# A change to a kernel

A Trainium2 kernel in Tile. Each change is traced through the code before it is run; then its result is given, and at the end why.

## The inputs

From the reference program:

~~~python
D_MODEL = 1024
BATCH = 1
SEQ = 256
DEPTH = 2
PLE_DIM = 256
N_MIXERS = 2
D_FF = 2816
FFN_HALF = 0.5
MLA_HEADS = 16
MLA_Q_RANK = 512
MLA_KV_RANK = 256
MLA_NOPE = 64
MLA_ROPE = 32
MLA_V = 64
ROPE_THETA = 10000.0
FOX_HEADS = 16
FOX_HEAD_DIM = 64
Q_BLOCK = 128
EPS = 1e-6
N_MLA_LAYERS = (DEPTH + N_MIXERS - 1) // N_MIXERS
N_FOX_LAYERS = DEPTH // N_MIXERS
DEPTH_2 = 1
CHUNK = 64
CONV_A_GROUPS = 8
CONV_A_GROUP_DIM = D_MODEL // 16
CONV_A_DIM = CONV_A_GROUPS * CONV_A_GROUP_DIM
CONV_A_WIDTH = 3
DN_HEADS = 4
DN_HEAD_DIM = D_MODEL // 8
DN_DIM = DN_HEADS * DN_HEAD_DIM
DN_CONV_WIDTH = 4
MIX_DIM = CONV_A_DIM + DN_DIM
IN_PROJ_DIM = 3 * CONV_A_DIM + 4 * DN_DIM + 2 * DN_HEADS
N_GROUPS = 4
EXPERTS_PER_GROUP = 8
N_EXPERTS = N_GROUPS * EXPERTS_PER_GROUP
TOP_K = 2
EXPERT_FF = D_MODEL // 2
MOE_BLOCK = 128
_drawn_inputs = setup_inputs
def setup_inputs(seed=0):
    out = dict(first_inputs(seed))
    for name, value in second_inputs(seed + 1).items():
        if name != "x":
            out[name + "_2"] = value
    return out
def setup_inputs(seed=0):
    import zlib
    import numpy as np
    out = dict(_drawn_inputs(seed))
    spreads = {}
    factors = {'dn_norm_g_2': 3.085, 'conv_a_norm_g_2': 2.703, 'ffn_norm_g_2': 2.696}
    for name, (base, spread) in spreads.items():
        noise = np.random.default_rng([zlib.crc32(name.encode()), seed]).standard_normal(out[name].shape)
        drawn = base * np.exp(spread * noise) if base else spread * noise
        out[name] = __import__('jax').numpy.asarray(drawn.astype(out[name].dtype))
    for name, factor in factors.items():
        out[name] = (out[name] * factor).astype(out[name].dtype)
    return out
~~~

## The kernel

This version passes the check below. Parts that the changes do not touch are left out, as marked.

~~~python
from contextlib import ExitStack
import numpy as np
import concourse.bass as bass
import concourse.tile as tile
from concourse import mybir
F32 = mybir.dt.float32
F32R = mybir.dt.float32r
BF16 = mybir.dt.bfloat16
I32 = mybir.dt.int32
AF = mybir.ActivationFunctionType
ALU = mybir.AluOpType
AX = mybir.AxisListType
PSUM = bass.MemoryType.PSUM
P = 128
T = 256
KD = 8
NFF = 22
EPS = 1e-6
CAP = 64
NWS = 4
SQP, KMP = 4, 2
MORE = (4, 3, 2, 1, 3, 4)
MLA = "l q0 k0 s n0 q1 k1 t0 S0 q2 S1 n1 t1 k2 V0 n2 S2 S3 q3 V1 k3 t2 V2 S4 e e V3 n3 o0 S5 t3 V4 V5 S6 o1 S7 e V6 e V7 o2 o3"
# ... lines 24 to 30 stand in the diff
    ("ffn1_0", 8), ("ffn1_1", 8), ("mix_0", 8), ("mix_1", 8), ("ffn2_0", 8), ("ffn2_1", 8),
    ("ple_0", 8), ("ple_1", 8), ("mix2", 8), ("ffn2nd", 8),
    ("qlat", 4), ("kvlat", 2), ("mlaq", 1), ("mlak", 1), ("foxq", 1), ("foxk", 1),
    ("conva", 12), ("convag", 4), ("dnconv", 48), ("dng", 1), ("final", 8),
]
_RV = [("qrope", 32), ("krope", 32), ("bf", 16), ("dt", 4), ("alog", 4), ("invf", 16)]
_CV = [("ident", 128), ("ones", 128), ("triu", 128), ("tris", 128),
       ("iota", CAP), ("rev", 8), ("rev4", 4)]
_C2 = [("ninf", 128), ("pinf", 128), ("lv0", 128), ("lvt", 6 * 128)]
_SW = [("kpe", 32), ("fox", 16), ("ba", 8), ("rt", 36)]
def _offs(cols):
    d, o = {}, 0
    for n, w in cols:
        d[n] = (o, w)
        o += w
    return d, o
GV, NGV = _offs(_GV)
RV, NRV = _offs(_RV)
CV, NCV = _offs(_CV)
C2, NC2 = _offs(_C2)
SW, NSW = _offs(_SW)
SHAPE = {"in": (8, 256), "out": (2, 1024), "proj": (2, 1024), "gate": (8, 256), "z": (8, 256), "uq": (4, 384),
         "ukv": (4, 512), "qkv": (8, 256), "wo": (4, 512)}
def stream_plan():
    s = []
    half = NFF // 2
    for l in range(2):
        for f in ("ffn1", "mixer", "ffn2", "ple"):
            if f.startswith("ffn"):
                for j in range(half):
                    s += [(f, l, "in", 2 * j), (f, l, "in", 2 * j + 1)]
                    if j >= 2:
                        s.append((f, l, "out", j - 2))
                s += [(f, l, "out", half - 2), (f, l, "out", half - 1)]
            elif f == "ple":
                s += [("ple", l, "gate", i) for i in range(4)]
            elif l == 0:
                s += [("mla", 0, "z", i) for i in range(3)]
                for a in MLA.split():
                    if a[0] in "qo":
                        s.append(("mla", 0, "uq" if a[0] == "q" else "wo", int(a[1])))
                    elif a in ("k0", "k2"):
                        s.append(("mla", 0, "ukv", int(a[1]) // 2))
                    elif a == "e" and ("ple", 0, "proj", 0) not in s:
                        s.append(("ple", 0, "proj", 0))
            else:
                for a in FOX.split():
                    if a[0] in "qkv":
                        s.append(("fox", 0, "qkv", 3 * int(a[1]) + "qkv".index(a[0])))
                    elif a[0] == "o":
                        s.append(("fox", 0, "wo", int(a[1])))
                    elif a == "e" and ("ple", 1, "proj", 0) not in s:
                        s.append(("ple", 1, "proj", 0))
    s += [("blk2", 0, n, i) for n in ("dk", "dq", "dv", "ah", "ac", "ab", "dz") for i in range(2)]
    s += [("blk2", 0, "wo", i) for i in range(4)]
    return s
class Chunk:
    def __init__(self, parts, nk, cols):
        self.parts, self.half, self.cols = parts, nk // len(parts), cols
    def _get(self, k, which):
        j = k % self.half
        return self.parts[k // self.half][which][:, j * self.cols:(j + 1) * self.cols]
    def hi(self, k):
        return self._get(k, 0)
    def lo(self, k):
        return self._get(k, 1)
class Pairs:
    def __init__(self, hi, lo):
        self.h, self.l = hi, lo
# ... lines 100 to 114 left out
class Builder:
# ... lines 116 to 120 left out
        self.pp = ep(tc.tile_pool(name="pp", bufs=1, space=PSUM))
# ... lines 122 to 131 left out
    def use(self, rings):
        self.order = [p for p, n in rings for _ in range(n)]
        self.at = -1
    def raw(self):
        self.at += 1
        return self.order[self.at % len(self.order)].tile([P, 2048], F32, tag="raw", name=self.nm("raw"))
# ... lines 138 to 141 left out
        self.ws = ep(tc.tile_pool(name="ws", bufs=NWS))
# ... lines 143 to 147 left out
    def ps(self):
        return self.pp.tile([P, 512], F32, tag="b", name=self.nm("pb"), bufs=2)
    def psf(self):
        return self.pp.tile([P, 512], F32, tag="f", name=self.nm("pf"), bufs=2)
    def ps2(self):
        return self.pp.tile([P, 2, 512], F32, tag="a", name=self.nm("pa"), bufs=2)
# ... lines 154 to 174 left out
    def more_consts(self):
# ... lines 176 to 179 left out
        raw = self.raw()
        o, wd = SW["rt"]
        nc.scalar.dma_start(raw[:, :KD * wd + P], self.ins["smallw"][:, KD * o:])
        nc.vector.tensor_copy(self.maskb, raw[:, KD * wd:KD * wd + P])
        self.rw = cp.tile([P, KD, wd], F32, name="rw")
        o, w_ = GV["ffn2nd"]
        nc.vector.tensor_mul(self.rw, raw[:, :KD * wd].rearrange("p (k c) -> p k c", k=KD), bc_last(self.gv[:, o:o + w_], wd))
    def load_small(self, pool, n):
        o, wd = SW[n]
        raw = pool.tile([P, KD, wd], F32, name=f"sw_{n}")
        self.nc.scalar.dma_start(raw, self.ins["smallw"][:, KD * o:KD * (o + wd)].rearrange("p (k c) -> p k c", k=KD))
        self.sw = [pool.tile([P, KD, wd], F32R, name=f"sw{x}_{n}") for x in "hl"]
# ... lines 192 to 202 left out
        raw, n, nk, cols = self.fetch(*key)
# ... lines 204 to 218 left out
    def part(self, key, s, r):
        nc, n = self.nc, r.shape[1]
        hi = self.ws.tile([P, 1024], F32R, tag="whi", name=self.nm("whi"))
        lo = self.ws.tile([P, 1024], F32R, tag="wlo", name=self.nm("wlo"))
        nc.scalar.copy(hi[:, :n], r)
# ... lines 224 to 237 left out
    def split(self, hi, lo, src, gain=None):
        nc = self.nc
        if gain is None:
            nc.scalar.copy(hi, src)
# ... lines 242 to 245 left out
    def tri(self, out, a, b, first, last, skip=False):
        nc = self.nc
        kw = dict(skip_group_check=skip)
        nc.tensor.matmul(out, a[0], b[0], start=first, stop=False, **kw)
        nc.tensor.matmul(out, a[0], b[1], start=False, stop=False, **kw)
        nc.tensor.matmul(out, a[1], b[0], start=False, stop=last, **kw)
    def rsqrt(self, pool, src, inv, tag, mult=None):
# ... lines 253 to 256 left out
        nc.vector.tensor_scalar(m, src, inv, EPS, ALU.mult, ALU.add)
        nc.vector.tensor_single_scalar(u.bitcast(I32), m.bitcast(I32), 1, ALU.logical_shift_right)
        nc.vector.tensor_scalar(r.bitcast(I32), u.bitcast(I32), -1, 0x5F3759DF, ALU.mult, ALU.add)
        for _ in range(3):
            nc.vector.tensor_mul(u, r, r)
            nc.vector.scalar_tensor_tensor(u, u, -0.5, m, ALU.mult, ALU.mult)
            nc.vector.scalar_tensor_tensor(r, u, 1.5, r, ALU.add, ALU.mult)
# ... lines 264 to 268 left out
    def xtiles(self):
        hi = [self.xp.tile([P, T], F32R, tag=f"xh{i}", name=self.nm("xh")) for i in range(KD)]
        lo = [self.xp.tile([P, T], F32R, tag=f"xl{i}", name=self.nm("xl")) for i in range(KD)]
        return Tiles(hi, lo)
    def prep(self, gname):
        X = self.xtiles()
        for k in range(KD):
            self.split(X.hi(k), X.lo(k), self.h[k // 2][:, k % 2], self.g(gname, k))
        return X
    def stats(self, bc=True):
# ... lines 279 to 292 left out
        pb = self.ps()
        for t in range(2):
            self.tok_bc(pb[:, t * P:(t + 1) * P], rT[:, t:t + 1])
        rB = self.sp.tile([P, T], F32, tag="rB", name=self.nm("rB"))
        nc.scalar.copy(rB, pb[:, :T])
        return rB, rT
    def tok_rstd(self, ss, inv):
        nc = self.nc
        pt = self.ps()
        for i, a in enumerate(ss):
# ... lines 303 to 306 left out
    def proj(self, jobs, nk, outer=False):
        if outer:
            for k in range(nk):
                for out, a, b, opens in jobs:
                    self.tri(out, a(k), b(k), k == 0 and opens, k == nk - 1, skip=True)
        else:
            for out, a, b, _ in jobs:
                for k in range(nk):
                    self.tri(out, a(k), b(k), k == 0, k == nk - 1)
    def ws_jobs(self, out, w, X, k0=0, cols=(0, 1), opens=True):
        jobs = []
        for n, s in enumerate(cols):
            c = slice(s * P, (s + 1) * P)
            jobs.append((out[:, n * T:(n + 1) * T], lambda k, c=c: (w.hi(k)[:, c], w.lo(k)[:, c]),
                         lambda k: (X.hi(k0 + k), X.lo(k0 + k)), opens and n == 0))
        return jobs
    def xs_job(self, out, w, X, t, c=None, k0=0, wk0=0, opens=True):
        ts = slice(t * P, (t + 1) * P)
        c = slice(None) if c is None else c
        return (out, lambda k: (X.hi(k0 + k)[:, ts], X.lo(k0 + k)[:, ts]),
                lambda k: (w.hi(wk0 + k)[:, c], w.lo(wk0 + k)[:, c]), opens)
    def small(self, n, X, meanwhile=lambda: None):
# ... lines 329 to 331 left out
        for k in range(KD):
            self.tri(pf, (hi[:, k], lo[:, k]), (X.hi(k), X.lo(k)), k == 0, k == KD - 1)
        f = self.sp.tile([P, T], F32, tag="smf", name=self.nm("smf"), bufs=1)[:wd]
        self.nc.scalar.copy(f, pf)
# ... lines 336 to 340 left out
    def add_h(self, i, ps, scale=1.0):
# ... lines 342 to 344 left out
        else:
            self.nc.vector.scalar_tensor_tensor(h, ps, scale, h, ALU.mult, ALU.add)
    def ffn(self, f, l):
        with self.tc.tile_pool(name="fp", bufs=2) as fp:
            self.ffn_(fp, f, l)
    def ffn_(self, fp, f, l):
        nc = self.nc
        X, rB = self.prep(f"{f}_{l}"), None
# ... lines 353 to 355 left out
        def out_pair(j):
# ... lines 357 to 359 left out
            order = [(d, s) for d in range(KD) for s in range(2)] if last else [(d, s) for s in range(2) for d in range(KD)]
            for d, s in order:
                c = slice(d * P, (d + 1) * P)
                ts = slice(s * T, (s + 1) * T)
                self.tri(acc[d // 2][:, (d % 2) * T:(d % 2 + 1) * T], (w.hi(s)[:, c], w.lo(s)[:, c]),
                         (ahi[:, ts], alo[:, ts]), j == 0 and s == 0 and d % 2 == 0, last and s == 1, skip=True)
                if last and s == 1 and d % 2 == 1:
                    self.add_h(d // 2, acc[d // 2], 0.5)
        for j in range(half):
            pgu = self.ps2()
            for s in range(2):
                w = self.w(f, l, "in", 2 * j + s)
                jobs = []
                for q in range(2):
                    jobs += self.ws_jobs(pgu[:, q, s * T:(s + 1) * T], w, X, cols=(q,))
                self.proj(jobs, KD, outer=j + s == 0)
                if j + s == 0:
                    rB, _ = self.stats()
# ... lines 378 to 390 left out
        raw = self.raw()
# ... lines 392 to 397 left out
    def ple_proj(self, l):
        raw = self.fetch("ple", l, "proj", 0)[0]
        for s in range(2):
            w = Chunk([self.part(("ple", l, "proj", 0), s, raw[:, s * 1024:(s + 1) * 1024])], 2, 512)
            for i in range(2):
                o = self.psf()
                self.proj(self.ws_jobs(o, w, self.XP, cols=(2 * i, 2 * i + 1)), 2)
                self.nc.scalar.copy(self.pps[:, 2 * s + i], o)
                yield
    def ple(self, l):
        with self.tc.tile_pool(name="fp", bufs=2) as fp:
            self.ple_(fp, l)
    def ple_(self, fp, l):
        nc, pps = self.nc, self.pps
        X = self.prep(f"ple_{l}")
        for i in range(4):
            o = self.psf()
            self.proj(self.ws_jobs(o, self.w("ple", l, "gate", i), X), KD, outer=i == 0)
            if i == 0:
                rB, _ = self.stats()
# ... lines 418 to 422 left out
    def attn_qk(self, pool, q, aug=None, scale=None):
# ... lines 424 to 443 left out
        for t, (a, b) in enumerate(span):
            nc.vector.tensor_reduce(mx[:, t], S[:, :, a:b], AX.X, ALU.max)
# ... lines 446 to 450 left out
        for j in range(2):
            for t, (a, b) in enumerate(span):
# ... lines 453 to 455 left out
        for j in range(2):
            for t, (a, b) in enumerate(span):
                nc.vector.tensor_scalar(p[:, j, a:b], p[:, j, a:b], rs[:, t, j:j + 1], None, ALU.mult)
        return p
    def attn_pv(self, pool, p, v, o):
        nc = self.nc
        pT = pool.tile([P, 2, 3 * P], F32, tag="pT", name=self.nm("pT"))
        for j in range(2):
# ... lines 464 to 466 left out
            if j == 0:
                nc.scalar.copy(pT[:, j], pt[:, :3 * P])
# ... lines 469 to 476 left out
    def attn_run(self, order, key, l, parts, O):
        proj, probs = self.ple_proj(l), {}
        for a in order.split():
# ... lines 480 to 486 left out
            elif a[0] == "e":
                next(proj)
            else:
                parts[a[0]](*([n] if a[1:] else []))
    def wo(self, key, X, hf, dh):
        w = self.w(key, 0, "wo", 2 * hf + dh)
        for i in range(2):
            o = self.psf()
            self.proj(self.ws_jobs(o, w, X, k0=4 * hf, cols=(2 * i, 2 * i + 1)), 4)
            self.add_h(2 * dh + i, o)
    def rope(self, pool, x, nh):
        nc = self.nc
        t = [pool.tile([P, 2, nh, 16], F32, tag=f"ro{nh}_{i}", name=self.nm("ro")) for i in range(4)]
        cb, sb = [a.rearrange("p t (o f) -> p t o f", o=1).broadcast_to([P, 2, nh, 16]) for a in (self.cos, self.sin)]
        x1, x2 = x[:, :, :, 0:16], x[:, :, :, 16:32]
        nc.vector.tensor_mul(t[0], x1, cb)
        nc.vector.tensor_mul(t[1], x2, sb)
        nc.vector.tensor_mul(t[2], x1, sb)
        nc.vector.tensor_mul(t[3], x2, cb)
        nc.vector.tensor_sub(x1, t[0], t[1])
        nc.vector.tensor_add(x2, t[2], t[3])
    def angles(self):
# ... lines 509 to 522 left out
        for nme, shift in (("sin", 0.0), ("cos", 0.25)):
            k = cp.tile([P, 2, 16], F32, name=f"k_{nme}")
            y = cp.tile([P, 2, 16], F32, name=f"y_{nme}")
            nc.vector.tensor_scalar(k, ang, 1.0 / two_pi, shift, ALU.mult, ALU.add)
            nc.vector.tensor_scalar(k, k, 12582912.0, None, ALU.add)
            nc.vector.tensor_scalar(k, k, -12582912.0, None, ALU.add)
            src = ang
            for c in parts:
                nc.vector.scalar_tensor_tensor(y, k, -c, src, ALU.mult, ALU.add)
                src = y
            if shift:
                nc.vector.tensor_scalar(y, y, float(np.pi / 2), None, ALU.add)
# ... lines 535 to 538 left out
    def mla(self):
        nc, tc = self.nc, self.tc
        with tc.tile_pool(name="mla", bufs=2) as mp, tc.tile_pool(name="mla1", bufs=1) as m1:
            X = self.prep("mix_0")
# ... lines 543 to 545 left out
            for i in range(3):
                if i == ZK:
                    pk = self.small("kpe", X)
                self.proj(self.ws_jobs(zs[i], self.w("mla", 0, "z", i), X), KD, outer=i == 0)
                if i == 0:
                    _, rT = self.stats(bc=False)
            if ZK > 2:
                pk = self.small("kpe", X)
# ... lines 554 to 565 left out
            def latent_norms():
# ... lines 567 to 571 left out
                for i, a in enumerate((sq[:, 0], sq[:, 4])):
# ... lines 573 to 590 left out
            G = {}
# ... lines 592 to 613 left out
            def norms(g):
# ... lines 615 to 625 left out
                nc.vector.tensor_reduce(ss[:, 0], sq1, AX.X, ALU.add)
                nc.vector.tensor_reduce(ss[:, 1], sq2, AX.X, ALU.add)
# ... lines 628 to 643 left out
                    d = mp.tile([96, 4, T], F32, tag=gn + "T", name=self.nm(gn))
# ... lines 645 to 667 left out
    def fox(self):
        nc, tc = self.nc, self.tc
        with tc.tile_pool(name="fox", bufs=2) as mp, tc.tile_pool(name="fox1", bufs=1) as m1, \
                tc.tile_pool(name="foxd", bufs=1, space=bass.MemoryType.DRAM) as dp:
            X, rT = self.prep("mix_1"), None
# ... lines 673 to 676 left out
            def decay():
                pf = self.small("fox", X)
                f = m1.tile([P, 2, 16], F32, name="ff")
                fa = m1.tile([P, 2, 16], F32, name="ffa")
                for t in range(2):
                    nc.vector.scalar_tensor_tensor(f[:, t], pf[:, t], rT[:, t:t + 1], self.r("bf"), ALU.mult, ALU.add)
# ... lines 683 to 691 left out
                nc.scalar.copy(rows[0], pc[:16, :T])
# ... lines 693 to 702 left out
            G = {}
# ... lines 704 to 706 left out
            def job(g, n):
                o = self.ps2()[:, 0] if g + n == 0 else self.psf()
                w = self.w("fox", 0, "qkv", 3 * g + n)
                return o, [self.xs_job(o[:, t * T:(t + 1) * T], w, X, t, opens=t == 0) for t in range(2)]
            def evac(g, n, o):
                for t in range(2):
                    dst = G[g]["v"][:, t] if n == 2 else G[g]["qk"][:, n, t].rearrange("p h d -> p (h d)")
                    nc.scalar.activation(dst, o[:, t * T:(t + 1) * T], AF.Copy, scale=rT[:, t:t + 1])
            def project(g, n):
# ... lines 716 to 719 left out
                self.proj(j, KD, outer=g + n == 0)
                if rT is None:
                    _, rT = self.stats(bc=False)
                evac(g, n, o)
            def norms(g):
# ... lines 725 to 728 left out
                nc.vector.tensor_reduce(ss, sq, AX.X, ALU.add)
                rr = self.rsqrt(mp, ss, 1.0 / 64, "hr")
                nc.vector.tensor_scalar(rr[:, 0:8], rr[:, 0:8], 64.0 ** -0.5, None, ALU.mult)
                nc.vector.tensor_mul(q16, q16, bc_last(rr, 64))
            def trans(g):
                tr = []
                for n, gn in ((0, "foxq"), (1, "foxk")):
                    d = mp.tile([P, 2, T], F32, tag=gn + "T", name=self.nm(gn))
                    pt = self.ps()
                    for t in range(2):
                        for j in range(2):
                            nc.tensor.transpose(pt[:, (j * 2 + t) * P:(j * 2 + t + 1) * P],
                                                G[g]["qk"][:, n, t, 2 * j:2 * j + 2].rearrange("p h d -> p (h d)"), self.ident)
                    df = d.rearrange("p j t -> p (j t)")
                    if n == 0:
                        nc.scalar.activation(df, pt, AF.Copy, scale=self.g(gn))
                    else:
                        nc.vector.tensor_scalar(df, pt, self.g(gn), None, ALU.mult)
                    tr.append(d)
                G[g]["tr"] = tr
            def qk(p):
                g, jj = p // 2, p % 2
                tr = G[g]["tr"]
                rows = slice(32 * g, 32 * g + 4)
                return self.attn_qk(mp, [(tr[0][j * 64:(j + 1) * 64, jj], tr[1][j * 64:(j + 1) * 64, jj]) for j in range(2)],
                                    aug=lambda j: (aug[rows, 0, 2 * jj + j], aug[rows, 1, 2 * jj + j]))
            def pv(p, pr):
                v, jj = G[p // 2]["v"], p % 2
                self.attn_pv(mp, pr, lambda j, t: v[:, t, (2 * jj + j) * 64:(2 * jj + j + 1) * 64], (O.hi(p), O.lo(p)))
            part = [lambda g, n=n: project(g, n) for n in range(3)]
            self.attn_run(FOX, "fox", 1, {"q": part[0], "k": part[1], "v": part[2], "d": decay, "n": norms, "t": trans,
                                          "S": qk, "V": pv}, O)
    def blk2(self):
        nc, tc = self.nc, self.tc
        Y = None
        self.ring(MORE[0])
        self.use(self.rings[:1])
        with tc.tile_pool(name="b2", bufs=2) as mp, tc.tile_pool(name="b21", bufs=1) as m1:
            ends = [ExitStack() for _ in range(3)]
            mc, mo, md = [e.enter_context(tc.tile_pool(name=f"b2{i}", bufs=1)) for i, e in enumerate(ends)]
            def end(n):
                ends.pop().close()
                self.ring(n)
                self.use(self.rings[:1])
            c2 = md.tile([P, NC2], F32, name="c2")
            nc.scalar.dma_start(c2, self.ins["c2"])
            cc = {n: c2[:, o:o + w_] for n, (o, w_) in C2.items()}
            X, rB, rT = self.prep("mix2"), None, None
            self.load_small(m1, "ba")
            PAD = 3
            def h4(a):
                return a.rearrange("p (h k) -> p h k", h=4)
            def m512(n):
                return mo.tile([P, 512], F32, tag=n, name=n)
            def sm(n, w_=8):
                return m1.tile([P, w_], F32, name=n)
            def scaled(n, dst, outer=False):
                nonlocal rB, rT
                for i in range(2):
                    o = self.psf()
                    self.proj(self.ws_jobs(o, self.w("blk2", 0, n, i), X), KD, outer=outer and i == 0)
                    if rB is None:
                        rB, rT = self.stats()
                    evac(dst, i, o)
            def evac(dst, i, o):
                nc.vector.tensor_mul(dst[:, 2 * i:2 * i + 2], o.rearrange("p (s t) -> p s t", s=2), bc_mid(rB, 2))
            def t4(a):
                return a.rearrange("p i (s t) -> p (i s) t", s=2)
            def padded():
                cb = mc.tile([P, 4, PAD + T], F32, tag="cb", name=self.nm("cb"), bufs=2)
                nc.vector.memset(cb[:, :, 0:PAD], 0.0)
                return cb
            dst, got = {}, set()
            def others():
                keys = [(n, i) for n in ("dq", "dv", "ah", "ac", "ab", "dz") for i in range(2)]
                w = self.w("blk2", 0, *keys[0])
# ... lines 805 to 817 stand in the diff
                    next(other)
            def until(n):
                while (n, 1) not in got:
                    next(other)
            def conv(y, cb, gname, k, first, stride):
                off = PAD + 1 - k
                for f in range(4):
                    nc.scalar.activation(y[:, f], cb[:, f, off:off + T], AF.Copy, scale=self.g(gname, first + f))
                    for j in range(1, k):
                        nc.vector.scalar_tensor_tensor(y[:, f], cb[:, f, off + j:off + j + T],
                                                       self.g(gname, stride * j + first + f), y[:, f], ALU.mult, ALU.add)
            def sq4():
                return m1.tile([P, 4, T], F32, tag="sq4", name=self.nm("sq4"))
            def scale_rows(yn, src, inv, ng, mult=None):
                ss = m1.tile([P, 2 * ng], F32, tag=f"ss{ng}", name=self.nm("ss"))
                for t in range(2):
                    nc.scalar.activation(yn[:, t], src(t), AF.Square)
                    nc.vector.tensor_reduce(ss[:, ng * t:ng * (t + 1)], yn[:, t].rearrange("p (g d) -> p g d", g=ng), AX.X,
                                            ALU.add)
                r = self.rsqrt(mp, ss, inv, f"nc{ng}", mult)
                for t in range(2):
                    nc.vector.tensor_mul(yn[:, t].rearrange("p (g d) -> p g d", g=ng),
                                         src(t).rearrange("p (g d) -> p g d", g=ng), bc_last(r[:, ng * t:ng * (t + 1)], 512 // ng))
            def rows():
                return sq4().rearrange("p h t -> p (h t)").rearrange("p (t c) -> p t c", t=2)
            def back(y, yn):
                pb = self.ps2()
                pf = pb.rearrange("p i t -> p (i t)")
                for t in range(2):
# ... lines 847 to 853 stand in the diff
                    for h in range(4):
                        nc.tensor.transpose(pt[:, t, h * P:(h + 1) * P], y[:, h, t * P:(t + 1) * P], self.ident)
                yn = rows()
                scale_rows(yn, lambda t: pt[:, t], inv, ng, mult)
                meanwhile()
                back(y, yn)
                return yn
            def conv_silu(ti, n, cb):
                y = (md if n == "dk" else m1).tile([P, 4, T], F32, tag=n, name=n)
                conv(y, cb, "dnconv", 4, 4 * ti, 12)
                nc.scalar.activation(y, y, AF.Silu)
                return y
            cb = padded()
            scaled("dk", cb[:, :, PAD:], True)
            kT = conv_silu(1, "dk", cb)
            order = ExitStack()
            order.enter_context(tc.manual_schedule(engines={mybir.EngineType.PE}))
            qcb = padded()
            dst["dq"] = qcb[:, :, PAD:]
            pb = self.small("ba", X, lambda: fill(FILL[0]))
            beta, al, ab, ea = sm("beta"), sm("al"), sm("ab"), sm("ea", 4)
            for t in range(2):
                ts = slice(4 * t, 4 * t + 4)
                nc.vector.tensor_scalar(beta[:, ts], pb[:, t, 0:4], rT[:, t:t + 1], None, ALU.mult)
                nc.vector.scalar_tensor_tensor(al[:, ts], pb[:, t, 4:8], rT[:, t:t + 1], self.r("dt"), ALU.mult, ALU.add)
            nc.vector.scalar_tensor_tensor(ab, al, -1.0, al, ALU.mult, ALU.max)
            nc.scalar.activation(ab, ab, AF.Exp, scale=-1.0)
            nc.scalar.activation(beta, beta, AF.Exp, scale=-1.0)
            nc.scalar.activation(ea, self.r("alog"), AF.Exp)
            nc.scalar.activation(ab, ab, AF.Ln, bias=1.0)
            nc.vector.tensor_scalar(beta, beta, 1.0, None, ALU.add)
            nc.vector.reciprocal(beta, beta)
            nc.vector.scalar_tensor_tensor(al, al, 0.0, ab, ALU.max, ALU.add)
            nc.vector.scalar_tensor_tensor(al.rearrange("p (t h) -> p t h", t=2), al.rearrange("p (t h) -> p t h", t=2),
                                           -1.0, bc_mid(ea, 2), ALU.mult, ALU.mult)
            fill(FILL[1])
            pg = self.ps()
            nc.tensor.matmul(pg[:, :8], self.c("triu"), al, start=True, stop=True)
            gc, eg, kd = sm("gc"), sm("eg", 4), sm("kd", 4)
            nc.vector.tensor_copy(gc, pg[:, :8])
            fill(FILL[2])
            vcb = []
            def decays():
                for t in range(2):
                    G = self.ps()
                    for h in range(4):
                        nc.tensor.matmul(G[:, h * P:(h + 1) * P], al[:, 4 * t + h:4 * t + h + 1].broadcast_to([P, P]),
                                         self.c("triu"), start=True, stop=True)
                    d, e = dec[t], decT[t]
                    if t == 0:
                        nc.vector.tensor_sub(kd, h4(G)[:, :, P - 1], gc[:, 0:4])
                    else:
                        nc.scalar.activation(egb, G, AF.Exp)
                    nc.vector.tensor_tensor(h4(d), h4(G), bc_last(gc[:, 4 * t:4 * t + 4], P), ALU.subtract)
                    nc.vector.scalar_tensor_tensor(h4(e), h4(d), 0.0, bc_mid(cc["ninf"], 4), ALU.min, ALU.add)
                    nc.vector.scalar_tensor_tensor(h4(d), h4(d), 0.0, bc_mid(cc["pinf"], 4), ALU.max, ALU.add)
                until("dq")
                vcb.append(padded())
                dst["dv"] = vcb[0][:, :, PAD:]
                fill(FILL[3])
            dec, decT = [m512("dec0"), m512("dec1")], [m512("decT0"), m512("decT1")]
            egb = m512("egb")
            kn = normed(kT, 1.0, meanwhile=decays)
            nc.scalar.activation(kd, kd, AF.Exp)
            kdec, qd = m512("kdec"), m512("qd")
            nc.vector.tensor_mul(h4(kdec), h4(kn[:, 0]), bc_last(kd, P))
            nc.scalar.activation(eg, gc[:, 4:8], AF.Exp)
            for t in range(2):
                nc.scalar.activation(dec[t], dec[t], AF.Exp, scale=-1.0)
            inT = decT
            XX, XT = [[md.tile([P, 512], F32, name=f"{n}{t}") for t in range(2)] for n in ("XX", "XT")]
            L = dec
            id4 = bc_mid(self.ident, 4)
            l0s = []
            fill(FILL[4])
            for t in range(2):
                ts = slice(t * P, (t + 1) * P)
                kk = self.ps()
                for h in range(4):
                    hs = slice(h * P, (h + 1) * P)
                    nc.tensor.matmul(kk[:, hs], kT[:, h, ts], kT[:, h, ts], start=True, stop=True)
                for h in range(4):
                    hs = slice(h * P, (h + 1) * P)
                    nc.vector.scalar_tensor_tensor(L[t][:, hs], kk[:, hs], beta[:, 4 * t + h:4 * t + h + 1], L[t][:, hs],
                                                   ALU.mult, ALU.mult)
                l0 = md.tile([P, 512], F32, tag="P2", name=self.nm("l0"), bufs=2)
                nc.vector.tensor_mul(h4(l0), h4(L[t]), bc_mid(cc["lv0"], 4))
# ... lines 941 to 946 stand in the diff
            for t in range(2):
                pt = self.ps()
                for h in range(4):
                    nc.tensor.transpose(pt[:, h * P:(h + 1) * P], l0s[t][:, h * P:(h + 1) * P], self.ident)
                nc.vector.tensor_sub(h4(XT[t]), id4, h4(pt))
                fill(FILL[6])
            def halves():
                return [self.psf() for _ in range(2)]
            def q_turn():
                until("dv")
                pt = halves()
                for t in range(2):
                    for h in range(4):
                        nc.tensor.transpose(pt[t][:, h * P:(h + 1) * P], qT[:, h, t * P:(t + 1) * P], self.ident)
                yn = rows()
                scale_rows(yn, lambda t: pt[t], 1.0, 4, 128.0 ** -0.5)
                return yn
            def q_back(yn):
                pb = halves()
                for t in range(2):
                    for h in range(4):
                        c = (2 * (h % 2) + t) * P
                        nc.tensor.transpose(pb[h // 2][:, c:c + P], yn[:, t, h * P:(h + 1) * P], self.ident)
                for i in range(2):
                    nc.scalar.copy(qT[:, 2 * i:2 * i + 2], pb[i].rearrange("p (s t) -> p s t", s=2))
                nc.vector.tensor_mul(h4(qd), qT[:, :, P:T], h4(egb))
            def q_k(_):
                for t, kq in enumerate(halves()):
                    ts = slice(t * P, (t + 1) * P)
                    for h in range(4):
                        nc.tensor.matmul(kq[:, h * P:(h + 1) * P], kT[:, h, ts], qT[:, h, ts], start=True, stop=True)
                    nc.vector.tensor_mul(inT[t], inT[t], kq)
            def v_turn(_):
                for t, pv in enumerate(halves()):
                    for h in range(4):
                        nc.tensor.transpose(pv[:, h * P:(h + 1) * P], vT[:, h, t * P:(t + 1) * P], self.ident)
                    nc.vector.tensor_mul(h4(bv[t]), h4(pv), bc_last(beta[:, 4 * t:4 * t + 4], P))
            bv = [md.tile([P, 512], F32, name=f"bv{t}") for t in range(2)]
            be = sm("be", 4)
            nc.vector.tensor_mul(be, beta[:, 4:8], eg)
            aside = {QT[0]: lambda _: q_turn(), QT[1]: q_back, QT[2]: q_k, QT[3]: v_turn}
            keep = None
            late = []
            for l in range(1, 7):
                pp, P2 = [], []
                for t in range(2):
                    for f in late[:1]:
                        late.pop(0)()
                    p2 = self.ps()
                    for h in range(4):
                        hs = slice(h * P, (h + 1) * P)
                        nc.tensor.matmul(p2[:, hs], L[t][:, hs], XT[t][:, hs], start=True, stop=True)
                    x = md.tile([P, 512], F32, tag="P2", name=self.nm("P2"), bufs=2)
# ... lines 1000 to 1008 stand in the diff
                    for h in range(4):
                        hs = slice(h * P, (h + 1) * P)
                        nc.tensor.matmul(px[:, hs], XX[t][:, hs], P2[t][:, hs], start=True, stop=True)
                    nc.vector.tensor_sub(XT[t], XT[t], px)
                    def turn(t=t, pt=pp[t][:, 1]):
                        for h in range(4):
                            hs = slice(h * P, (h + 1) * P)
                            nc.tensor.transpose(pt[:, hs], XT[t][:, hs], self.ident)
# ... lines 1017 to 1022 stand in the diff
                    hs = slice(h * P, (h + 1) * P)
                    a, b = f(h, hs)
                    nc.tensor.matmul(o[:, hs], a, b, start=True, stop=True)
                return o
# ... lines 1027 to 1035 stand in the diff
            fill(FILL[8])
            o = per_head(lambda h, hs: (kT[:, h, P:T], S1[:, hs]))
            nc.vector.tensor_mul(h4(r1), h4(o), bc_last(be, P))
            nc.vector.tensor_sub(r1, bv[1], r1)
            fill(FILL[9])
            nc.scalar.copy(vn1, per_head(lambda h, hs: (XT[1][:, hs], r1[:, hs])))
            end(MORE[1])
            yb = m1.tile([P, 4, T], F32, tag="dv", name="yb")
            yn = rows()
            po = []
            for t in range(2):
                o = self.ps()
                for h in range(4):
                    hs = slice(h * P, (h + 1) * P)
                    if t == 0:
                        nc.tensor.matmul(o[:, hs], inT[0][:, hs], vn0[:, hs], start=True, stop=True)
                    else:
                        nc.tensor.matmul(o[:, hs], qd[:, hs], S1[:, hs], start=True, stop=False)
                        nc.tensor.matmul(o[:, hs], inT[1][:, hs], vn1[:, hs], start=False, stop=True)
                po.append(o)
                if t == 0:
                    fill(FILL[10])
            end(MORE[2])
            scale_rows(yn, lambda t: po[t], 1.0 / 128, 4)
            until("ac")
            nc.vector.tensor_mul(cb[:, :, PAD:], cb[:, :, PAD:], ah)
            ya = m1.tile([P, 4, T], F32, tag="dq", name="ya")
            conv(ya, cb, "conva", 3, 0, 4)
            fill(FILL[11])
            back(yb, yn)
            until("ab")
            nc.vector.tensor_mul(ya, ya, ah)
            end(MORE[3])
            sz = sq4()
            dst["dz"] = sz
            fill(FILL[12])
            normed(ya, 1.0 / 64, 8, meanwhile=lambda: fill(FILL[13]))
            until("dz")
            nc.scalar.activation(sz, sz, AF.Silu)
            order.close()
            Y = self.xtiles()
            for k in range(4):
                self.split(Y.hi(k), Y.lo(k), ya[:, k], self.g("convag", k))
            nc.vector.tensor_mul(yb, yb, sz)
            for k in range(4):
                self.split(Y.hi(4 + k), Y.lo(4 + k), yb[:, k], self.g("dng"))
        self.stat.close()
        self.ring(MORE[4])
        self.use(self.rings[:1])
        for i in range(4):
            self.wo("blk2", Y, i // 2, i % 2)
    def moe(self):
        nc, tc = self.nc, self.tc
        with tc.tile_pool(name="moe", bufs=1) as mp, tc.tile_pool(name="moe1", bufs=1) as m1:
            def sm(shape, n):
                return m1.tile(shape, F32, name=n)
            def wide():
                return [self.ps(), self.ps()]
            bank = self.psf
            self.ring(MORE[5])
            self.use(self.rings[1:-1] + self.rings[:1] + self.rings[-1:])
            pl = bank()[:, 0:72].rearrange("p (t c) -> p t c", t=2)
            pts, ht, tr = [], {}, [self.ps2(), self.ps2()]
            def logits(ks):
                for t in range(2):
                    for k in ks:
                        nc.tensor.matmul(pl[:, t], self.h[k // 2][:, k % 2, t * P:(t + 1) * P], self.rw[:, k],
                                         start=k == 0 and t == 0, stop=k == KD - 1, skip_group_check=True)
            def turn(t, hf):
# ... lines 1105 to 1109 left out
            def keep():
                for t, hf, pt in pts:
                    if (t, hf) not in ht:
                        ht[t, hf] = self.h[2 * hf + t].rearrange("p k t -> p (k t)")
                        nc.scalar.copy(ht[t, hf], pt)
# ... lines 1115 to 1122 left out
            nc.scalar.copy(gl, pl[:, :, 0:4])
# ... lines 1124 to 1127 left out
            def first_max(src, m, oh, rev):
# ... lines 1129 to 1131 left out
                nc.vector.tensor_reduce(m, src, AX.X, ALU.max)
                yield
                nc.vector.tensor_tensor(w, src, bc_last(m, n), ALU.is_equal)
                yield
                nc.vector.tensor_mul(w, w, rev)
                yield
                nc.vector.tensor_reduce(mi, w, AX.X, ALU.max)
                yield
                nc.vector.tensor_tensor(oh, rev, bc_last(mi, n), ALU.is_equal)
                yield
            gm, goh = sm([P, 2], "gm"), sm([P, 2, 4], "goh")
            mm = sm([P, 2, 8], "mm")
            def experts():
                yield from first_max(el, mm[:, 0], oh1, self.c("rev"))
                nc.vector.scalar_tensor_tensor(e2, oh1, NEG, el, ALU.mult, ALU.add)
                yield
                yield from first_max(e2, mm[:, 1], oh2, self.c("rev"))
                nc.vector.tensor_add(me, oh1, oh2)
            groups = first_max(gl, gm, goh, self.c("rev4"))
            for _ in experts():
                next(groups, None)
# ... lines 1153 to 1161 left out
            nc.vector.scalar_tensor_tensor(rk, pr[:, :64].rearrange("p (t e) -> p t e", t=2), 1.0, Mf, ALU.add, ALU.mult)
# ... lines 1163 to 1185 left out
            def gather(p, oh, mm=nc.tensor.matmul):
                xe = mp.tile([P, KD, 2 * CAP], F32, tag="xe", name=self.nm("xe"))
# ... lines 1188 to 1211 left out
            for t, hf, _ in pts:
# ... lines 1213 to 1221 left out
            nc.vector.tensor_reduce(ms2, mm.rearrange("p w (t g) -> p (w t) g", t=2), AX.X, ALU.add)
# ... lines 1223 to 1228 left out
            nc.vector.scalar_tensor_tensor(g1, x2, 1.0, gp, ALU.add, ALU.mult)
# ... lines 1230 to 1239 left out
            nc.vector.tensor_reduce(mx, rk.rearrange("p t e -> p (t e)"), AX.X, ALU.max)
            seq = [12 * p + i for n in range(17) for p, r in ((n, range(8)), (n - 1, range(8, 12))) for i in r if 0 <= p < 16]
            cur, place, ahead = [], [0], len(self.order) - 1
            def load(i):
                assert seq[place[0]] == i
                place[0] += 1
                while len(cur) < min(192, place[0] + ahead):
# ... lines 1247 to 1253 left out
            for p in range(17):
                if p < 16:
                    pgu = wide()
                    for k in range(KD):
                        raw = load(12 * p + k)
                        for q in range(2):
                            for e in range(2):
                                c = (2 * e + q) * 512
                                mm_(pgu[q][e * 64:(e + 1) * 64], xe[:, k, e * CAP:(e + 1) * CAP],
                                                 raw[:, c:c + 512], start=k == 0, stop=k == KD - 1)
# ... lines 1264 to 1274 left out
                if p > 0:
                    for q in range(2):
# ... lines 1277 to 1287 left out
                        nc.scalar.copy(y, py)
                        ys.append(y)
                if p == 3:
                    pt = bank()
                    tr_(pt[:1, :P], mx, self.ident)
                    nc.vector.tensor_reduce(m0, pt[:1, :P], AX.X, ALU.max)
# ... lines 1294 to 1306 left out
            def finish():
                fg = mp.tile([P, KD, P], F32, tag="xe", name=self.nm("fg")).rearrange("p k c -> p (k c)")
                for q in range(2):
                    pb = self.ps()
                    for k in range(4):
                        self.tok_bc(pb[:, k * P:(k + 1) * P], self.g("final", 4 * q + k))
                    nc.scalar.copy(fg[:, q * 512:(q + 1) * 512], pb)
# ... lines 1314 to 1335 left out
    def overflow(self, m1, mp, wide, bank, rk, GAf, gain, rT, ht, acc):
# ... lines 1337 to 1345 left out
        for t in range(2):
            hT = mp.tile([P, KD, P], F32, tag="xe", name=self.nm("ohT"))
# ... lines 1348 to 1354 left out
            with tc.For_i(0, 16, 1) as p:
                for e in range(2):
                    raws = [load(p, e, i) for i in range(12)]
                    pgu = wide()
                    for k in range(KD):
                        for q in range(2):
                            nc.tensor.matmul(pgu[q], hT[:, k], raws[k][:, q * 512:(q + 1) * 512],
                                             start=k == 0, stop=k == KD - 1)
# ... lines 1363 to 1379 left out
    def run(self):
# ... lines 1381 to 1393 left out
        for l in range(2):
# ... lines 1395 to 1399 left out
            with self.tc.tile_pool(name="ph", bufs=1) as ph:
# ... lines 1401 to 1416 left out
def pack(I):
# ... lines 1418 to 1442 left out
    A["gv"] = np.ascontiguousarray(cat([gv[n] for n, _ in _GV], 1))
# ... lines 1444 to 1446 left out
    A["rv"] = np.ascontiguousarray(np.broadcast_to(cat([rv[n] for n, _ in _RV])[None], (P, NRV)))
# ... lines 1448 to 1458 left out
    A["cv"] = np.ascontiguousarray(cat([np.asarray(cv[n], np.float32) for n, _ in _CV], 1))
    A["c2"] = np.ascontiguousarray(cat([np.asarray(cv[n], np.float32) for n, _ in _C2], 1))
# ... lines 1461 to 1463 left out
    A["smallw"] = np.ascontiguousarray(cat([_kt(sw[n]).reshape(P, -1) for n, _ in _SW] + [cv["cmask"].astype(np.float32)], 1))
    ukv = _f(I["mla_w_ukv"])[0].reshape(256, 16, 128)
    off2 = {"ah": 0, "ab": 512, "ac": 1024, "dq": 1536, "dk": 2048, "dv": 2560, "dz": 3072}
    plan = stream_plan()
    wall = np.empty((len(plan), P, 2048), np.float32)
    for n, (f, l, kind, i) in enumerate(plan):
# ... lines 1470 to 1500 left out
    for e in range(32):
        gu = cat([wg[e], wu[e]], 1).reshape(KD, P, 2, 512)
# ... lines 1503 to 1520 left out
~~~

## The check

Each version is built for the chip and then run in the instruction-level simulator with its race detector on. The run must end, and the outputs must be finite and agree with the reference within bounds. A version can fail by a data race, a semaphore race, a deadlock, NaN or inf, wrong values, a read of memory that it has not written, or a refusal by the build. The simulator fills memory that was never written with NaN and refuses most reads of bytes that still belong to an earlier tile. Tile gives a tile its slot at its first write; tiles of one tag take their slots in the order in which the code first writes them, while other ready work may be reordered; a deadlock over slots is found when the kernel is built. The race detector takes semaphore waits and drains, with what follows from them, as order. Queue order serves between TensorE's matmuls and transposes, except in the row-tile case below; on another engine it does not order a compute instruction's write after an earlier compute instruction's read, whatever the distance. It also counts as data races, when nothing orders them, two engines on one PSUM bank and 32-partition quadrant, reads included; two matmuls from different row tiles of one tiling mode into one bank and quadrant; and two Pool instructions in which different Q7 cores both read or both write the same 16 partitions, the cores being counted from each operand's start partition. A wait on an engine's compute instruction covers its earlier compute instructions. Most reads of SBUF or PSUM bytes last written under another tensor's name are refused, padding included.

## Change 1, to the kernel above

~~~diff
--- before.py
+++ after.py
@@ -24,7 +24,8 @@
 FOX = "q0 k0 d n0 q1 k1 t0 n1 v0 v1 S0 t1 q2 V0 k2 S1 n2 v2 S2 q3 V1 t2 S3 k3 n3 V2 v3 e e t3 S4 V3 V4 S5 S6 o0 V5 S7 o1 e V6 V7 e o2 o3"
 PRB = 2
 ZK, KVB = 3, 0
-FILL = (4, 20, 4, 4, 3, 4, 2, 3, 3, 4, 2, 10, 5, 20)
+FILL = (4, 26, 2, 20, 4, 5, 3, 3, 3, 4, 3, 10, 5, 20)
+LEV = ((0, 3), (2, 2), (0, 1), (0, 1), (0, 0), (0, 0))
 QT, VC = (1, 3, 4, 5), 2
 NEG = -1.0e30
 _GV = [
@@ -805,13 +806,17 @@
                 for j, (n, i) in enumerate(keys):
                     w, now = j + 1 < len(keys) and self.w("blk2", 0, *keys[j + 1]), w
                     o = self.psf()
-                    for s, (out, x, y, _) in enumerate(self.ws_jobs(o, now, X)):
-                        for k in range(KD):
-                            self.tri(out, x(k), y(k), k == 0, k == KD - 1)
-                            if s == 1 and k == KD - 1:
-                                evac(dst[n], i, o)
-                                got.add((n, i))
-                            yield
+                    jobs = self.ws_jobs(o, now, X)
+                    steps = [(s, k) for s in range(2) for k in range(KD)]
+                    if j == len(keys) - 1:
+                        steps = [(s, k) for k in range(KD) for s in range(2)]
+                    for s, k in steps:
+                        out, x, y, opens = jobs[s]
+                        self.tri(out, x(k), y(k), k == 0 and (opens or j + 1 < len(keys)), k == KD - 1, skip=True)
+                        if s == 1 and k == KD - 1:
+                            evac(dst[n], i, o)
+                            got.add((n, i))
+                        yield
             other = others()
             def fill(n):
                 for _ in range(n):
@@ -847,7 +852,8 @@
                     for h in range(4):
                         c = (2 * h + t) * P
                         nc.tensor.transpose(pf[:, c:c + P], yn[:, t, h * P:(h + 1) * P], self.ident)
-                nc.scalar.copy(y, t4(pb))
+                for i in range(2):
+                    nc.scalar.copy(y[:, 2 * i:2 * i + 2], pb[:, i].rearrange("p (s t) -> p s t", s=2))
             def normed(y, inv, ng=4, mult=None, meanwhile=lambda: None):
                 pt = self.ps2()
                 for t in range(2):
@@ -941,6 +947,8 @@
                 nc.vector.tensor_sub(h4(XX[t]), id4, h4(l0))
                 l0s.append(l0)
             qT = conv_silu(0, "dq", qcb)
+            ah = mc.tile([P, 4, PAD + T], F32, tag="cb", name="ah", bufs=2)[:, :, PAD:]
+            dst["ah"] = dst["ab"] = ah
             for t in range(2):
                 nc.scalar.activation(decT[t], decT[t], AF.Exp)
             fill(FILL[5])
@@ -1000,9 +1008,13 @@
                     nc.vector.tensor_mul(h4(x), h4(p2), bc_mid(cc["lvt"][:, (l - 1) * P:l * P], 4))
                     P2.append(x)
                 if l == VC:
+                    until("dv")
                     vT = conv_silu(2, "dv", vcb[0])
+                    cb = padded()
+                    dst["ac"] = cb[:, :, PAD:]
                 if l in aside:
                     keep = aside[l](keep)
+                fill(LEV[l - 1][0])
                 for t in range(2):
                     pp.append(self.ps2())
                     px = pp[t][:, 0]
@@ -1017,6 +1029,7 @@
                         nc.scalar.copy(XX[t], pt)
                     if l < 6:
                         late.append(turn)
+                fill(LEV[l - 1][1])
             def per_head(f):
                 o = self.ps()
                 for h in range(4):
@@ -1027,9 +1040,6 @@
             vn0, S1 = [mo.tile([P, 512], F32, tag=f"dec{i}", name=n) for i, n in enumerate(("vn0", "S1"))]
             r1 = mo.tile([P, 512], F32, tag="egb", name="r1")
             vn1 = mo.tile([P, 512], F32, tag="kdec", name="vn1")
-            ah = mc.tile([P, 4, PAD + T], F32, tag="cb", name="ah", bufs=2)[:, :, PAD:]
-            cb = padded()
-            dst["ah"], dst["ac"], dst["ab"] = ah, cb[:, :, PAD:], ah
             nc.scalar.copy(vn0, per_head(lambda h, hs: (XT[0][:, hs], bv[0][:, hs])))
             fill(FILL[7])
             nc.vector.tensor_copy(S1, per_head(lambda h, hs: (kdec[:, hs], vn0[:, hs])))
~~~

### Trace

1. The hunks in order.
 - H1: `FILL` gets new counts; `LEV` is added, six pairs, one per level.
 - H2: `others()` builds `jobs`, and for the last key walks (k, s) instead of (s, k). It touches one PSUM tile `o` of tag "f" per key.
 - H3: `back` copies `pb` (tag "a", two banks) bank by bank instead of in one copy.
 - H4: `ah` (tag "cb", pool `mc`) and `dst["ah"]`, `dst["ab"]` move up, to after `conv_silu(0, "dq", qcb)`.
 - H5: at l == VC, `until("dv")`, `cb = padded()` and `dst["ac"]` are added; `fill(LEV[l - 1][0])` runs after the asides.
 - H6: `fill(LEV[l - 1][1])` runs at the end of each level.
 - H7: the old `ah`, `cb` and `dst` lines go.

2. H2, start flags. For keys 0 to 10, `k == 0 and (opens or j + 1 < len(keys))` starts both halves at k = 0, as before. The s = 1 start clears the bank's bits when half 0 is already complete, so nothing is lost. For key 11 the walk is (k0,s0), (k0,s1), ..., (k7,s1). `ws_jobs` gives `opens` only for n == 0, so s0 starts and s1 does not. The PSUM page of the Trainium skill says a start clears the whole bank's bits, and that a matmul without it overwrites where the bit is clear. Half 1's columns therefore begin with an overwrite, and half 0 keeps its sums. The last step is s = 1, k = 7, so `evac` comes once, after both halves. Values are right.

3. H3. `y[:, 2 * i:2 * i + 2]` is [P, 2, 256] and `pb[:, i]` rearranged is [P, 2, 256]. Column c = (2h + t)·128 puts h = 0, 1 in bank 0 and h = 2, 3 in bank 1, which matches the old `t4`. ScalarE may read PSUM. This closes.

4. Does any `next(other)` run past the end, or write to a missing `dst`? There are 12 keys of 16 steps, 192 in all. Ends: dq 32, dv 64, ah 96, ac 128, ab 160, dz 192. The first evac of each comes at 16, 48, 80, 112, 144, 176. Counting, with `small` calling `meanwhile` once (that line is left out):
 - FILL[0] gives 4, FILL[1] gives 30, FILL[2] gives 32, so dq is complete.
 - In `decays`, `until("dq")` does nothing, `dst["dv"]` is set, and FILL[3] gives 52.
 - FILL[4] gives 56, FILL[5] gives 61, and FILL[6] inside `for t in range(2)` gives 64, then 67.
 - Level 1 adds 0 and 3: 70. Level 2: 72, 74. Level 3: 75. Level 4: 76. Levels 5 and 6 add none.
 - FILL[7] 79, FILL[8] 82, FILL[9] 86, FILL[10] 89, `until("ac")` 128, FILL[11] 138, `until("ab")` 160, FILL[12] 165, FILL[13] 185, `until("dz")` 192.
 No overrun. `dst["ah"]` exists before 80 and `dst["ac"]` before 112. This closes.

5. H4, H5, tag "cb" with two slots. First writes in code order: dk's `cb`, `qcb`, `vcb[0]`, then the new `cb` (its memset at l = 2), then `ah` (evac at step 80, in FILL[8]). The new `cb` can take the slot of `qcb`, whose last read is the dq convolution before the levels. `ah` can take the slot of `vcb[0]`, read last by `conv_silu(2, "dv", vcb[0])` at l = 2. Both releases precede the writes. Only `[:, :, PAD:]` of `ah` is read, written by evac; the pad of `cb` comes from the memset. The ab evac over `ah` follows the multiply that reads ah, which Tile orders. No fault here.

6. Tag "f" has two slots: `self.pp.tile([P, 512], F32, tag="f", ..., bufs=2)`. `others()` holds one from step 1 to step 16 of each key. Who else takes "f" while the generator is suspended? `halves()` returns `[self.psf() for _ in range(2)]`, used by the asides at levels 1, 3, 4 and 5 (`QT = (1, 3, 4, 5)`).

7. The count before the change: 4, 24, 28, `until("dq")` 32, 36, 39, 43, 45, 47, then `until("dv")` in `q_turn` gives 64. No fill stood inside the levels, so every aside ran at 64. That is exactly a key's end: the `o` of dv1 had its last matmul and its evac already issued, so both "f" slots could be had.

8. After the change, the count at the level-1 aside is 67. Key ah0 covers steps 65 to 80, so its `o` has three steps done and thirteen to go, and holds one "f" slot. `until("dv")` in `q_turn` returns at once, since ("dv", 1) went into `got` at step 64. Then `pt = halves()`: the transposes into `pt[0]` take the second slot. Those into `pt[1]` need a slot from `o` or from `pt[0]`.

9. Can `pt[0]` be released first? `scale_rows` reads `src(t)` by Square for t = 0 and 1, then calls one `rsqrt` on `ss` covering both, and only then multiplies `src(0)`. The last read of `pt[0]` thus needs `pt[1]` to have been written. `pt[0]` cannot be released first.

10. Can `o` of ah0 be released first? It needs steps 68 to 80 of the generator; step 68 is issued by `fill(LEV[0][1])` at the end of level 1, and step 80 in FILL[8]. All these matmuls come after the `pt[1]` transposes in code order. Could TensorE take them earlier? `order.enter_context(tc.manual_schedule(engines={mybir.EngineType.PE}))` is open from before FILL[0] until `order.close()` after `until("dz")`, and by its name it fixes TensorE to the written order. Then `pt[1]` waits for `o`, and `o`'s matmuls stand behind `pt[1]` on the same queue: a cycle.

11. Does the finding rest on the one left-out call in `small`? With `meanwhile` not called, the count would be 63, and `until("dv")` would bring level 1 to 64. Level 1 then still adds 3, and level 2 adds 4, so level 3 begins at 71, again inside ah0. There `q_back` writes `pb[0]` (h 0, 1), `pb[1]` (h 2, 3), and for t = 1 `pb[0]` again, before either copy. `pb[1]` needs a slot that neither `pb[0]` nor `o` can give: the same cycle. The result does not depend on that line.

12. The remaining asides: `q_k` and `v_turn` finish with each half before the next, so a single slot would serve them. The level code itself uses `ps` and `ps2`, other tags. Tags "b", "f" and "a" take 2 + 2 + 4 = 8 banks, so no bank is spare.

13. Weighing: the start flags, the split copy, the counts and the "cb" order all close. The slot cycle over tag "f" at the level-1 aside is met on every schedule that keeps TensorE in written order, and slot cycles are found at the build. Only a scheduler free to pull the ah0 matmuls ahead would escape it. The forecast is a deadlock.

Verdict before the run: it deadlocks (chance of passing: 8 in 100).

### Result

The version deadlocked.

~~~text
DeadlockException: Deadlock detected!
Tile raw1917_14528 (needed by I-14529, InstDMACopy from kernel.py::1258) is waiting for a slot of tag 'raw' of pool 'wr2' (bufs=4); all of that tag's slots are held by raw1895_14468, raw1896_14470, raw1897_14472, raw1898_14474.
Tile raw1914_14510 (needed by I-14511, InstDMACopy from kernel.py::1258) is waiting for a slot of tag 'raw' of pool 'wr1' (bufs=3); all of that tag's slots are held by raw1892_14462, raw1893_14464, raw1894_14466.
Tile whi1769_13459 (needed by I-13461, InstTensorCopy from kernel.py::224) is waiting for a slot of tag 'whi' of pool 'ws' (bufs=4); all of that tag's slots are held by whi1698_12943, whi1700_12947, whi1711_13082, whi1713_13086.
Tile pf1721_13119 (needed by I-13124, InstMatmult from kernel.py::968) is waiting for a slot of tag 'f' of pool 'pp' (bufs=2); all of that tag's slots are held by pf1715_13090, pf1720_13118.
Tile raw1789_13636 (needed by I-13637, InstDMACopy from kernel.py::218) is waiting for a slot of tag 'raw' of pool 'wr0' (bufs=2); all of that tag's slots are held by raw1768_13457, raw1783_13576.
If the tiles on a line above must be live at the same time, raise bufs= for their tag or give some of them another tag.
  line 1526, in kernel: with tile.TileContext(nc) as tc:
~~~

## Trying a fix

Steps 6 to 11 found it. pf1721, needed at line 968, is `pt[1]` of `q_turn`; pf1715 is the suspended `o` of ah0 and pf1720 is `pt[0]`. The raw and whi waits follow. `q_turn` needs another tag; `q_back` needs one half at a time.

~~~diff
--- before.py
+++ after.py
@@ -963,19 +963,18 @@
             def q_turn():
                 until("dv")
-                pt = halves()
+                pt = self.ps2()
                 for t in range(2):
                     for h in range(4):
-                        nc.tensor.transpose(pt[t][:, h * P:(h + 1) * P], qT[:, h, t * P:(t + 1) * P], self.ident)
+                        nc.tensor.transpose(pt[:, t, h * P:(h + 1) * P], qT[:, h, t * P:(t + 1) * P], self.ident)
                 yn = rows()
-                scale_rows(yn, lambda t: pt[t], 1.0, 4, 128.0 ** -0.5)
+                scale_rows(yn, lambda t: pt[:, t], 1.0, 4, 128.0 ** -0.5)
                 return yn
             def q_back(yn):
-                pb = halves()
-                for t in range(2):
-                    for h in range(4):
-                        c = (2 * (h % 2) + t) * P
-                        nc.tensor.transpose(pb[h // 2][:, c:c + P], yn[:, t, h * P:(h + 1) * P], self.ident)
-                for i in range(2):
-                    nc.scalar.copy(qT[:, 2 * i:2 * i + 2], pb[i].rearrange("p (s t) -> p s t", s=2))
+                for i, pb in enumerate(halves()):
+                    for t in range(2):
+                        for h in (2 * i, 2 * i + 1):
+                            c = (2 * (h % 2) + t) * P
+                            nc.tensor.transpose(pb[:, c:c + P], yn[:, t, h * P:(h + 1) * P], self.ident)
+                    nc.scalar.copy(qT[:, 2 * i:2 * i + 2], pb.rearrange("p (s t) -> p s t", s=2))
                 nc.vector.tensor_mul(h4(qd), qT[:, :, P:T], h4(egb))
             def q_k(_):
~~~

At level 1 no `pp` tile is live and `late` is empty, so `q_turn` can take one slot of tag "a"; its reads need no later TensorE work. At level 3 `q_back` completes and copies one half before the other, so one "f" slot serves beside `o`. All fill counts stay. The risk is a further slot cycle or a race among the fills inside the levels, hidden until now; the recount finds none. Chance of passing: 84 in 100.

The patched version passed the check.

The run confirms that the patched version builds and passes, though not on a chip. It does not test the two edits apart. The patch cures the fault and keeps every fill count of the change. It adds two waits: `q_turn` holds one of two "a" slots, so the level's second `ps2` tile must wait for its reads, and `q_back`'s second half waits for the first copy. The cause cites step 11, whose "the count would be 63" is false: `until("dq")` makes it 67. `q_k` and `v_turn` need no mending, since each half is read before the next is written.

## Why change 1 failed

The rule is that two tiles of one tag that must be live together need two slots, and a tile whose remaining TensorE steps are written later, on a queue kept in written order, holds its slot until those steps have run. Here it left only one of the two slots of tag "f". The slot count stands in the code and the message; that a slot is taken at the first write is stated in the check.

Before the change the fills reached 47 and `until("dv")` in `q_turn` brought them to 64, a key's end, and no level added steps. No `o` was open at any aside.

On a chip. The build stops while the instructions are being ordered, so no program exists and nothing reaches a chip.

The trace in hindsight. Steps 8 to 10 decided it, and the message confirms the waiting transpose.

Step 11 is false: "the count would be 63" without the `meanwhile` call. `until("dq")` lifts 28 to 32 in `decays`, so the count is 67 either way. Its "level 3 begins at 71" should be 74, and the cycle would already stand at level 1. The order that it gives for `q_back` holds, and at 74 steps that aside would have met the same shortage; no run showed it alone.

Step 4 rested on the left-out `small`, harmlessly. Step 10 took the meaning of `manual_schedule` from its name; the deadlock is consistent with it. The pass of the patched version, with all counts kept, fits the closing of steps 2 to 5.

To carry over. When interleaved filler matmuls are re-counted, compute where in its accumulation the filler stops at each point that takes several tiles of the same PSUM tag, and check whether the open tile leaves enough slots under a fixed TensorE order.
